# A change to a kernel

A Trainium2 kernel in raw Bass. Each change is traced through the code before it is run; then its result is given, and at the end why.

## The inputs

From the reference program:

~~~python
D_MODEL = 1024
BATCH = 1
SEQ = 256
DEPTH = 2
DEC_BATCH = 8
DEC_SEQ = 8
PAST_LEN = 2048
PAGE_SIZE = 128
BRANCH_WIDTH = D_MODEL // 2
N_BRANCH = 3
LRU_WIDTH = BRANCH_WIDTH
LRU_BLOCKS = 8
LRU_BLOCK = LRU_WIDTH // LRU_BLOCKS
CONV_WIDTH = 4
LRU_C = 8.0
MLA_HEADS = 8
QK_NOPE = 64
QK_ROPE = 32
QK_HEAD = QK_NOPE + QK_ROPE
V_HEAD = BRANCH_WIDTH // MLA_HEADS
Q_LORA = D_MODEL // 4
KV_LORA = D_MODEL // 4
ROPE_THETA = 10000.0
Q_BLOCK = 128
ATTN_SCALE = QK_HEAD ** -0.5
CHUNK = 128
SGU_WIDTH = BRANCH_WIDTH
SGU_GROUPS = 4
SGU_GROUP_DIM = SGU_WIDTH // SGU_GROUPS
D_FF = ((8 * D_MODEL + 3 * 256 - 1) // (3 * 256)) * 256
EPS = 1e-6
NEG_INF = -1e30
OFF_CQ = LRU_WIDTH
OFF_CKV = OFF_CQ + Q_LORA
OFF_KPE = OFF_CKV + KV_LORA
OFF_U = OFF_KPE + QK_ROPE
OFF_V = OFF_U + SGU_WIDTH
OFF_G = OFF_V + SGU_WIDTH
IN_WIDTH = OFF_G + N_BRANCH * D_MODEL
kernel_name = 'hybrid_rglru_mla_chunkmlp_decode_step'
~~~

The reference program's inputs, by name, type and shape:

~~~text
x_prompt: float32 [1, 256, 1024]
x_sample: float32 [8, 8, 1024]
cache_kv_latent: float32 [2, 160, 128, 256]
cache_k_rope: float32 [2, 160, 128, 32]
page_table: int32 [8, 16]
state_rglru_h: float32 [2, 8, 512]
state_rglru_conv: float32 [2, 8, 3, 512]
attn_norm: float32 [2, 1024]
w_in: float32 [2, 1024, 5152]
conv_w: float32 [2, 4, 512]
conv_b: float32 [2, 512]
lru_gate_a_w: float32 [2, 8, 64, 64]
lru_gate_a_b: float32 [2, 8, 64]
lru_gate_x_w: float32 [2, 8, 64, 64]
lru_gate_x_b: float32 [2, 8, 64]
lru_lambda: float32 [2, 512]
q_a_norm: float32 [2, 256]
w_uq: float32 [2, 256, 768]
kv_a_norm: float32 [2, 256]
w_ukv: float32 [2, 256, 1024]
q_nope_norm: float32 [2, 64]
q_rope_norm: float32 [2, 32]
k_nope_norm: float32 [2, 64]
k_rope_norm: float32 [2, 32]
sgu_ln_g: float32 [2, 512]
sgu_ln_b: float32 [2, 512]
sgu_w: float32 [2, 4, 128, 128]
sgu_b: float32 [2, 4, 128]
w_branch: float32 [2, 3, 512, 1024]
w_out: float32 [2, 1024, 1024]
ffn_norm: float32 [2, 1024]
w_gate: float32 [2, 1024, 2816]
w_up: float32 [2, 1024, 2816]
w_down: float32 [2, 2816, 1024]
~~~

## The kernel

This version passes the check below. Parts that the changes do not touch are left out, as marked.

~~~python
from contextlib import ExitStack
import numpy as np
import concourse.bass as bass
from concourse import mybir
DEPTH, D, SEQ, NB, NT = 2, 1024, 256, 8, 8
TS = NB * NT
T = SEQ + TS
KT = D // 128
H, DN, DR, DV = 8, 64, 32, 64
HT = H * NT
KVL = 256
PAGE, NPG, PAST, NPHYS = 128, 16, 2048, 160
NF = 2816 // 128
UNIT = 1024
SLOTS = 3
N_A, N_D, N_E, N_F, N_G = 19, 36, 8, 2 * NF, NF
UNITS = N_A + N_D + N_E + N_F + N_G
U_D, U_E, U_F, U_G = N_A, N_A + N_D, N_A + N_D + N_E, N_A + N_D + N_E + N_F
# ... lines 19 to 31 left out
MERGE = (0, 2, 1)
PAIR_BANK = (4, 6, 7, 5)
def _columns(parts):
    at, n = {}, 0
    for name, width in parts:
        at[name] = (n, n + width)
# ... lines 38 to 45 left out
def build_program(nc, ins, outs):
# ... lines 47 to 71 left out
    y2_hi, y2_lo = sb("y2_hi", [128, 4, T], f32r), sb("y2_lo", [128, 4, T], f32r)
# ... lines 73 to 106 left out
    ge = sb("ge", [128, 4, T], on=st3)
# ... lines 108 to 185 left out
        def at(self, l, n):
            return l * self.per_layer + (n + self.credit)
# ... lines 188 to 247 left out
    y2h = Signal("y2_hi_ready", 1)
    y2_ready = Signal("y2_ready", 1)
# ... lines 250 to 470 left out
    def _(pool):
# ... lines 472 to 496 left out
        for l in range(DEPTH):
# ... lines 498 to 553 left out
            for r in range(2):
                rows = slice(32 * r, 32 * r + 32)
# ... lines 556 to 616 left out
            def split_probabilities(q, k):
# ... lines 618 to 623 left out
                at, src = slice(4 * (k % 2), 4 * (k % 2) + 4), prob[:, 4 * k:4 * k + 4, :]
# ... lines 625 to 632 left out
            def rows_lo(q, m):
                pool.wait_ge(rows_hi.sem, rows_hi.at(l, q * (NPG // 2) + (m + 1)))
                pool.sem_inc(waits_passed, 1)
                at, src = slice(2 * (m % 2), 2 * (m % 2) + 2), slice(2 * (m % 4), 2 * (m % 4) + 2)
                nc.gpsimd.tensor_tensor(r_lo[:, at, :], rrow[:, src, :], f(r_hi[:, at, 0:KVL]), ALU.subtract).then_inc(rows_split.sem, 1)
            def sequence(b, par, values=True, last=False):
                for c in range(NCH):
# ... lines 640 to 645 left out
                    if c == 0 and isinstance(b, int) and b == 0:
                        pool.wait_ge(y2_ready.sem, y2_ready.at(l, 1))
# ... lines 648 to 685 left out
    def _(pe):
# ... lines 687 to 691 left out
        def tiles(out, slot, pairs, first=True, last=True):
            for n, (t, a_hi, a_lo) in enumerate(pairs):
                c = slice(128 * t, 128 * t + 128)
                for m, (w, a) in enumerate(((w_hi, a_hi), (w_hi, a_lo), (w_lo, a_hi))):
                    done = mm(out, w[:, slot, c], a, start=first and n == 0 and m == 0,
                              stop=last and n == len(pairs) - 1 and m == 2)
            return done
# ... lines 699 to 702 left out
        def unit_by_tiles(l, u, slot, bank, half):
            pe.wait_ge(lo_done.sem, lo_done.at(l, u + 1))
            pe.wait_ge(bank_free[bank].sem, banks.take(l, bank))
            for k in range(KT):
                pe.wait_ge(h_ready.sem, h_ready.at(l, half * KT + k + 1))
                done = tiles(PS[:, bank, 0:T], slot, [(k, h_hi[:, k, :], h_lo[:, k, :])], first=k == 0, last=k == KT - 1)
            done.then_inc(unit_done.sem, 1)
# ... lines 710 to 717 left out
        def project(l):
# ... lines 719 to 775 left out
            for j, b in enumerate((0, 1, 2, 7)):
                pe.wait_ge(bank_free[b].sem, banks.take(l, b))
                c = slice(32 + 128 * (j % 2), 160 + 128 * (j % 2))
# ... lines 779 to 790 left out
            grouped(PS[:, 6, 0:T], ones[:], [ge[:, j, :] for j in range(4)]).then_inc(var_mm.sem, 1)
# ... lines 792 to 847 left out
        def prompt_attention(l):
            def scores(h):
# ... lines 850 to 852 left out
                for qt, c0, n in ((0, 0, 128), (1, 128, 256)):
                    t = slice(128 * qt, 128 * qt + 128)
# ... lines 855 to 950 left out
        def sequence(l, b, par, tail=True, values=True, older=True):
            for p in range(NPG):
# ... lines 953 to 965 left out
                if tail and p == 11:
                    seq_max(l, b - 1, 4)
                if tail and p == 13:
# ... lines 969 to 977 left out
        def pages(l):
            for b in range(4):
                pe.wait_ge(bank_free[b].sem, banks.last(l, b))
            sequence(l, 0, 0, tail=False, values=False, older=False)
# ... lines 982 to 990 left out
        def pages_end_and_first_round(l):
# ... lines 992 to 1027 left out
            pe.wait_ge(y2_ready.sem, y2_ready.at(l, 1))
# ... lines 1029 to 1039 left out
        y_tiles = [(y0_hi, y0_lo), (y1_hi, y1_lo), (y2_hi, y2_lo)]
# ... lines 1041 to 1057 left out
        def ffn(l):
            def merged_product(m, ks):
                for k in ks:
                    if m == 0:
                        pe.wait_ge(mg.sem, mg.at(l, k + 1))
                    done = tiles(PS[:, m % 4, 0:T], (U_E + m) % SLOTS, [(k, mg_hi[:, k, :], mg_lo[:, k, :])],
                                 first=k == 0, last=k == KT - 1)
                return done
# ... lines 1066 to 1126 left out
    def _(act):
# ... lines 1128 to 1185 left out
        def project(l):
# ... lines 1187 to 1251 left out
            A(ge[:], va[:], ACT.Square).then_inc(gsq.sem, 1)
# ... lines 1253 to 1260 left out
            A(ge[:], ge[:], ACT.Tanh, scale=GELU_C).then_inc(gth.sem, 1)
# ... lines 1262 to 1274 left out
            A(ge[:], mu[:], ACT.Ln, bias=ones[:, 0:1])
# ... lines 1276 to 1282 left out
            A(ge[:], va[:], ACT.Square).then_inc(varsq.sem, 1)
# ... lines 1284 to 1287 left out
        def spatial_and_attention_inputs(l):
# ... lines 1289 to 1296 left out
            for r in (2, 3):
                rows = slice(32 * r, 32 * r + 32)
# ... lines 1299 to 1331 left out
        def prompt_attention(l):
# ... lines 1333 to 1346 left out
            A(ge[:], ua[:], ACT.Square).then_inc(gsq.sem, 1)
            for h in range(H):
                if h + 1 < H:
                    exps(h + 1)
                if h == 1:
                    act.wait_ge(garg.sem, garg.at(l, 2))
                    A(ge[:], ge[:], ACT.Tanh, scale=GELU_C).then_inc(gth.sem, 1)
                if h == 4:
                    act.wait_ge(sgu_y.sem, sgu_y.at(l, 2))
                    A(y2_hi[:], ge[:], ACT.Copy).then_inc(y2h.sem, 1)
# ... lines 1357 to 1376 left out
        def page_rows_hi(l, q, m):
# ... lines 1378 to 1380 left out
            at, src = slice(2 * (m % 2), 2 * (m % 2) + 2), slice(2 * (m % 4), 2 * (m % 4) + 2)
# ... lines 1382 to 1398 left out
        def sequence(l, b, par, tail=True, last=False):
# ... lines 1400 to 1402 left out
            for p in range(NPG):
# ... lines 1404 to 1414 left out
                if not tail and p in (4, 8):
                    split(l, U_D + p // 4 - 1)
                if not tail and p == 10:
# ... lines 1418 to 1422 left out
                if tail and p == 0:
                    seq_log(l, b - 1, 1 - par)
                if tail and p == 2:
                    seq_rs(l, b - 1, 1 - par)
                if tail and p == 14:
# ... lines 1428 to 1432 left out
        def pages(l):
            sequence(l, 0, 0, tail=False)
# ... lines 1435 to 1530 left out
    def _(dve):
# ... lines 1532 to 1538 left out
        def lo(out, whole, hi_):
            return V.tensor_tensor(out, whole, f(hi_), ALU.subtract)
        def over(t, n, at=1):
# ... lines 1542 to 1571 left out
        def project(l):
# ... lines 1573 to 1610 left out
            lo(cq_lo[:], cq[:], cq_hi[:]).then_inc(clo.sem, 1)
# ... lines 1612 to 1627 left out
            lo(lat_lo[:], lat[:], lat_hi[:]).then_inc(clo.sem, 1)
# ... lines 1629 to 1631 left out
            V.scalar_tensor_tensor(ge[:], ge[:], GELU_A, va[:], ALU.add, ALU.mult).then_inc(garg.sem, 1)
# ... lines 1633 to 1643 left out
            V.scalar_tensor_tensor(va[:], ge[:], 1.0, va[:], ALU.add, ALU.mult).then_inc(gelu.sem, 1)
# ... lines 1645 to 1653 left out
            for r in range(2):
                rows = slice(64 * r, 64 * r + 64)
# ... lines 1656 to 1660 left out
            V.tensor_tensor(mu[:], mu[:], ge[:], ALU.subtract).then_inc(lru_diff.sem, 1)
# ... lines 1662 to 1696 left out
        def spatial_and_attention_inputs(l):
# ... lines 1698 to 1702 left out
            lo(y0_lo[:], ti[:], y0_hi[:]).then_inc(y0_ready.sem, 1)
        def new_latent_lo(l):
            dve.wait_ge(latnew_ready.sem, latnew_ready.at(l, 1))
            low = latnew[TS:2 * TS, 0:KVL]
            lo(low, PS[TS:2 * TS, 2, 0:KVL], low).then_inc(latnew_ready.sem, 1)
# ... lines 1708 to 1715 left out
        def spatial_gelu(l, g):
            dve.wait_ge(gth.sem, gth.at(l, 2))
            V.scalar_tensor_tensor(ua[:, g, :], ge[:, g, :], 1.0, ua[:, g, :], ALU.add, ALU.mult)
        def spatial_gated(l, g):
            dve.drain()
            V.scalar_tensor_tensor(ge[:, g, :], ua[:, g, :], 0.5, va[:, g, :], ALU.mult, ALU.mult).then_inc(sgu_y.sem, 1)
        def prompt_attention(l):
# ... lines 1723 to 1747 left out
            V.scalar_tensor_tensor(ge[:], ge[:], GELU_A, ua[:], ALU.add, ALU.mult).then_inc(garg.sem, 1)
# ... lines 1749 to 1752 left out
            first, second = slice(0, 2), slice(2, 4)
# ... lines 1754 to 1762 left out
            pages_lo(l, 0, 0)
            normalised(5)
            normalised(6)
            masked_max(7)
            pair_lo(l, 0)
            normalised(7)
            pair_lo(l, 1)
            pages_lo(l, 0, 1)
            pair_lo(l, 2)
            pair_lo(l, 3)
        def pair_lo(l, j):
            dve.wait_ge(y1h.sem, y1h.at(l, j + 1))
            lo(y1_lo[:, j, 0:SEQ], PS[:, PAIR_BANK[j], 0:SEQ], y1_hi[:, j, 0:SEQ])
            release(PAIR_BANK[j])
        def pages_lo(l, b, c):
            dve.wait_ge(pt_hi.sem, pt_hi.at(l, b * NCH + (c + 1)))
            lo(lt_lo[:, c % 2].rearrange("p j (i c) -> p j i c", i=CHUNK), tpage[:, c % TBUF, :, 0:4].rearrange("p i j c -> p j i c"),
               lt_hi[:, c % 2, 0:4].rearrange("p j (i c) -> p j i c", i=CHUNK)).then_inc(pt_lo.sem, 1)
        def normed_scores(l, b, par, second):
            dve.wait_ge(s_rs.sem, s_rs.at(l, b + 1))
            half = NPG // 2
            at = slice(half, NPG) if second else slice(0, half)
            inv = kss[:, par, at].rearrange("p a (h o) -> p a h o", o=1).to_broadcast([128, half, H, NT])
            by_head = sraw[:, par, at].rearrange("p a (h t) -> p a h t", h=H)
            V.tensor_tensor(by_head, by_head, inv, ALU.mult)
        def with_rotary_scores(l, b, par, second):
            half = NPG // 2
            at = slice(half, NPG) if second else slice(0, half)
            dve.drain()
            V.tensor_tensor(sraw[:, par, at], sraw[:, par, at], srot[:, par, at], ALU.add)
        def rotary_scores(l, b, c, par):
            V.tensor_reduce(srot[:, par, 2 * c:2 * c + 2].rearrange("p v c -> p (v c)"),
                            PS[:, 6 - c % 2, 0:4 * HT].rearrange("p (s x) -> p x s", s=2), AX.X, ALU.add).then_inc(rot_added.sem, 1)
        def of_seq(t, b):
            return t[:, b, :] if isinstance(b, int) else t[:, bass.ds(b, 1), :].rearrange("p o c -> p (o c)")
        def halves_max(l, b, par):
            dve.drain()
            V.tensor_tensor(srot[:, par, 0:NPG // 2], sraw[:, par, 0:NPG // 2], sraw[:, par, NPG // 2:NPG], ALU.max)
        def page_max(l, b, par):
            dve.drain()
            V.tensor_reduce(m1[:], srot[:, par, 0:NPG // 2].rearrange("p a c -> p c a"), AX.X, ALU.max)
            dve.drain()
            V.tensor_tensor(m1[0:TS, :], m1[0:TS, :], of_seq(snew, b)[0:TS], ALU.max).then_inc(s_m1.sem, 1)
        def row_max(l, b, bank):
            dve.wait_ge(s_m1T.sem, s_m1T.at(l, b + 1))
            V.tensor_reduce(mx[0:HT, 0:1], PS[0:HT, bank, 0:128], AX.X, ALU.max)
            dve.drain()
            V.tensor_scalar_mul(mx[0:HT, 1:1 + HT], cst("ident")[0:HT, 0:HT], mx[0:HT, 0:1]).then_inc(s_diag.sem, 1)
        def shift(l, b, par, bank):
            dve.wait_ge(s_mb.sem, s_mb.at(l, b + 1))
            mb = PS[:, bank, 128:128 + HT]
            V.tensor_tensor(nope(par), nope(par), over(mb, NPG), ALU.subtract)
            if not (isinstance(b, int) and b == 0):
                dve.wait_ge(pv_mm.sem, pv_mm.at(l, b * NPG + (1 - NPG)))
            V.tensor_tensor(snp[:], of_seq(snew, b), mb, ALU.subtract).then_inc(s_sub.sem, 1)
        def copy_values(l, b):
            dve.wait_ge(pv_mm.sem, pv_mm.at(l, b * NPG + NPG))
            V.tensor_copy(olat[:], PS[:, 7, 0:ROW]).then_inc(s_ev.sem, 1)
        def normalise(l, b, bank):
            dve.wait_ge(s_l.sem, s_l.at(l, b + 1))
            V.reciprocal(linv[:], PS[:, bank, 320:322])
            dve.drain()
            V.tensor_scalar_mul(olat[:, 0:KVL], olat[:, 0:KVL], linv[:, 0:1]).then_inc(s_o.sem, 1)
        def keep(l, b, bank):
            dve.wait_ge(s_oT.sem, s_oT.at(l, b + 1))
            for k in range(2):
                last = V.tensor_copy(olatT[:, k, :, bass.ds(b * NT, NT)],
                                     PS[:, bank, 192 + 64 * k:256 + 64 * k].rearrange("p (h t) -> p h t", h=H))
            last.then_inc(s_done.sem, 1)
        def sequence(l, b, par, tail=True, older=True, last=False):
            for p in range(NPG):
                s = p % 2
                if p % CHUNK == 0:
                    if isinstance(b, int) and b == 0 and p == 0:
                        pass
                    elif p + CHUNK < NPG:
                        pages_lo(l, b, p // CHUNK + 1)
                    elif not last:
                        pages_lo(l, b + 1, 0)
                dve.wait_ge(pk_sq.sem, pk_sq.at(l, b * NPG + (p + 1)))
# ... lines 1843 to 1854 stand in the diff
                    normed_scores(l, b - 1, 1 - par, p == 5)
                if tail and p in (4, 6):
                    with_rotary_scores(l, b - 1, 1 - par, p == 6)
                if older and p == 7:
                    normalise(l, b - 3, 4)
                if tail and p == 7:
                    halves_max(l, b - 1, 1 - par)
                if tail and p == 9:
                    page_max(l, b - 1, 1 - par)
                if tail and p == 11:
                    row_max(l, b - 1, 4)
                if tail and p == 13:
                    shift(l, b - 1, 1 - par, 4)
        def pages(l):
            sequence(l, 0, 0, tail=False, older=False)
            sequence(l, 1, 1, older=False)
            sequence(l, 2, 0, older=False)
            with dve.Fori(0, (NB - 4) // 2) as i:
                sequence(l, 2 * i + 3, 1)
                sequence(l, 2 * i + 4, 0)
            sequence(l, NB - 1, 1, last=True)
        def branch(l, r, o):
            n, a = MERGE[o // 4], o % 4
            j = 3 * a + n
            if o % 2:
                dve.wait_ge(unit_done.sem, unit_done.at(l, U_D + ROUND * r + 12 + o // 2 + 1))
            else:
                dve.wait_ge(proj_mm.sem, proj_mm.at(l, 6 * r + o // 2 + 1))
            dve.wait_ge(gate_th.sem, gate_th.at(l, 12 * r + j + 1))
            if n == 0:
                V.scalar_tensor_tensor(acc[:, a, :], th[:, j, :], 1.0, PS[:, a, 0:T], ALU.add, ALU.mult)
                release(a)
            else:
                V.scalar_tensor_tensor(th[:, j, :], th[:, j, :], 1.0, PS[:, a, 0:T], ALU.add, ALU.mult)
                release(a)
                last = V.tensor_tensor(acc[:, a, :], acc[:, a, :], th[:, j, :], ALU.add)
                if n == MERGE[2]:
                    last.then_inc(mg_sum.sem, 1)
        def gate(l, r, j):
            dve.wait_ge(unit_done.sem, unit_done.at(l, U_D + ROUND * r + j + 1))
            V.tensor_tensor(th[:, j, :], PS[:, j % 4, 0:T], rb[:], ALU.mult).then_inc(z_scaled.sem, 1)
            release(j % 4)
        def merged_lo(l, k):
            dve.wait_ge(mgh.sem, mgh.at(l, k + 1))
            lo(mg_lo[:, k, :], acc[:, k % 4, :], mg_hi[:, k, :]).then_inc(mg.sem, 1)
        def pages_end_and_first_round(l):
            b = NB - 1
            copy_values(l, b - 2)
            split(l, U_D + 2)
            gate(l, 0, 0)
            normalise(l, b - 2, 4)
            for second in (False, True):
                normed_scores(l, b, 1, second)
                with_rotary_scores(l, b, 1, second)
            split(l, U_D + 3)
            gate(l, 0, 1)
            keep(l, b - 2, 4)
            halves_max(l, b, 1)
            page_max(l, b, 1)
            split(l, U_D + 4)
            gate(l, 0, 2)
            row_max(l, b, 5)
            split(l, U_D + 5)
            gate(l, 0, 3)
            shift(l, b, 1, 5)
            split(l, U_D + 6)
            gate(l, 0, 4)
            copy_values(l, b - 1)
            split(l, U_D + 7)
            gate(l, 0, 5)
            split(l, U_D + 8)
            normalise(l, b - 1, 4)
            gate(l, 0, 6)
            split(l, U_D + 9)
            keep(l, b - 1, 4)
            gate(l, 0, 7)
            split(l, U_D + 10)
            gate(l, 0, 8)
            split(l, U_D + 11)
            gate(l, 0, 9)
# ... lines 1935 to 1946 left out
            lo(y1_lo[:, :, SEQ:T], PS[:, 6, 0:4 * TS].rearrange("p (j t) -> p j t", j=4), y1_hi[:, :, SEQ:T]).then_inc(y1_ready.sem, 1)
# ... lines 1948 to 1968 left out
        def ffn(l):
# ... lines 1970 to 1980 left out
            def hidden(fi, c, i, step, gb, ub, s):
# ... lines 1982 to 1996 left out
                if isinstance(fi, int):
                    lo(hid_lo[:, fi, :], fhd[:, s, :], hid_hi[:, fi, :]).then_inc(hid.sem, 1)
                else:
                    lo(hid_lo[:, bass.ds(fi, 1), :].rearrange("p o t -> p (o t)"), fhd[:, s, :],
# ... lines 2001 to 2047 left out
def _layer_stream(p, l):
# ... lines 2049 to 2057 left out
    for r in range(2):
        for m in range(4 * r, 4 * r + 4):
            units.append(gates[:, m])
        part = br[4 * r:4 * r + 4][:, :, list(MERGE)].transpose(2, 0, 1, 3, 4).reshape(6, 2, 128, 4, 128)
        units.append(part.transpose(0, 2, 1, 3, 4).reshape(6, 128, 8, 128))
# ... lines 2063 to 2103 left out
def _spatial_small(w):
    o = np.zeros((128, 4, TS), w.dtype)
    for b in range(NB):
        r = slice(NT * b, NT * b + NT)
# ... lines 2108 to 2158 left out
~~~

## The check

Each version is built for the chip and then run in the instruction-level simulator with its race detector on. The run must end, and the outputs must be finite and agree with the reference within bounds. A version can fail by a data race, a semaphore race, a deadlock, NaN or inf, wrong values, a read of memory that it has not written, or a refusal by the build. The simulator fills memory that was never written with NaN and refuses most reads of bytes that still belong to an earlier tile. The race detector takes semaphore waits and drains, with what follows from them, as order. Queue order serves between TensorE's matmuls and transposes, except in the row-tile case below; on another engine it does not order a compute instruction's write after an earlier compute instruction's read, whatever the distance. It also counts as data races, when nothing orders them, two engines on one PSUM bank and 32-partition quadrant, reads included; two matmuls from different row tiles of one tiling mode into one bank and quadrant; and two Pool instructions in which different Q7 cores both read or both write the same 16 partitions, the cores being counted from each operand's start partition. A wait on an engine's compute instruction covers its earlier compute instructions. Most reads of SBUF or PSUM bytes last written under another tensor's name are refused, padding included.

## Change 1, to the kernel above

~~~diff
--- before.py
+++ after.py
@@ -1843,12 +1843,15 @@
                 V.tensor_reduce(kss[:, par, p, :], ksqp[:, s, :].rearrange("p (h c) -> p h c", h=H), AX.X, ALU.add).then_inc(pk_ss.sem, 1)
                 if p % CHUNK == 1:
                     rotary_scores(l, b, p // CHUNK, par)
-                if not tail and p in (4, 8):
+                if not tail and p in (1, 3):
+                    part = slice(p - 1, p + 1)
+                    dve.wait_ge(y2h.sem, y2h.at(l, 1))
+                    last = lo(y2_lo[:, part], ge[:, part], y2_hi[:, part])
+                    if p == 3:
+                        last.then_inc(y2_ready.sem, 1)
+                if not tail and p in (5, 9):
                     split(l, U_D + p // 4 - 1)
-                if not tail and p == 2:
-                    dve.wait_ge(y2h.sem, y2h.at(l, 1))
-                    lo(y2_lo[:], ge[:], y2_hi[:]).then_inc(y2_ready.sem, 1)
-                if not tail and p == 6:
+                if not tail and p == 7:
                     dve.wait_ge(sn_ready.sem, sn_ready.at(l, 1))
                     V.tensor_copy(snew[TS:2 * TS], snew[0:TS]).then_inc(sn_ready.sem, 1)
                 if tail and p in (3, 5):
~~~

### Trace

1. Diff, in order.
   - At p in (1, 3) of the sequence with `tail=False`, the `y2_lo` subtraction is done in two halves over `part`. It reads `ge` and `y2_hi`, waits on `y2h`, binds `last`, and increments `y2_ready` at p == 3 only.
   - The DVE `split` moves from p in (4, 8) to (5, 9).
   - The old one-piece `y2_lo` at p == 2 goes.
   - The `snew` copy moves from p == 6 to p == 7.

2. Halves. p = 1 gives `slice(0, 2)` and p = 3 gives `slice(2, 4)`, which together cover all four columns of `y2_lo[128, 4, T]`. The operands `ge[:, part]` and `y2_hi[:, part]` match in shape, [128, 2, T], in SBUF on the Vector engine. Legal.

3. Do both halves read finished data? ACT waits `sgu_y.at(l, 2)` before `A(y2_hi[:], ge[:], ACT.Copy).then_inc(y2h.sem, 1)`, and each half waits `y2h.at(l, 1)`. That wait covers the earlier DVE writes of `ge` as well, through ACT's `sgu_y` wait.

4. Is `y2_ready` still correct? `Signal("y2_ready", 1)` expects one increment per layer, and p == 3 gives one. It sits on the second half, and a wait on an engine's instruction covers the earlier half. Pool's `y2_ready.at(l, 1)` at b = 0, c = 0 now needs DVE to pass `pk_sq` 4 rather than 3. What Pool issues behind that wait, and what page 3's square needs, is left out, so no fault is shown there.

5. Splits: 5 // 4 - 1 = 0 and 9 // 4 - 1 = 1, the same units `U_D` and `U_D + 1` in the same order. The `snew` copy at p = 7 still comes before `page_max` of sequence 0, which runs at p = 9 of b = 1. Nothing opens from these moves in the printed lines.

6. Does the new name `last` collide? The function is `def sequence(l, b, par, tail=True, older=True, last=False)`, so `last` is its parameter. It is read at the loop head: `elif not last: pages_lo(l, b + 1, 0)`. The new `last = lo(...)` overwrites it with the object that `then_inc` is called on.

7. Run of `sequence(l, 0, 0, tail=False, older=False)`. `rotary_scores` fills `2 * c:2 * c + 2` at `p % CHUNK == 1`, so CHUNK here is 2 and NCH is 8.
   - p = 0: `pass`.
   - p = 1: `last` becomes an instruction.
   - p = 2, 4, ..., 12: `pages_lo(l, 0, 2)` to `pages_lo(l, 0, 7)`.
   - p = 3: `last` is rebound to the second half.
   - p = 14: 14 + 2 < 16 is false, so `elif not last` is reached. An instruction object is truthy unless its class says otherwise, so the branch is skipped and `pages_lo(l, 1, 0)` is never emitted.

8. What follows for `pt_lo`? Each `pages_lo` increments it once. Prompt attention gives c = 0 and 1 of b = 0; sequence 0 now gives c = 2 to 7, a total of 8. Sequence 1 begins at p = 0 with `pages_lo(l, 1, 1)`, so count 9 arrives with chunk 1's low part in `lt_lo[:, 1]`. `lt_lo[:, 0]` still holds chunk 6 of sequence 0. From there the count is one behind at every chunk.

9. Can the kernel run on? If ACT makes chunk 1's high part before page 0's square, count 9 lets TensorE take chunk 0 with a stale low part. If ACT makes it after, DVE waits on `pt_hi` 10 while page 16 waits on `pt_lo` 9: a stop at once. ACT's order and the TensorE wait are left out.

10. The end in the first case. Layer 0 should give 64 increments of `pt_lo` (8 sequences of 8 chunks); only 63 are emitted. At b = 7 the last is `pages_lo(l, 7, 7)` at p = 12, and p = 14 adds none under `last=True`. A consumer of chunk 7 that waits for 64 never passes, and DVE at p = 14 waits `pk_sq.at(l, 7 * NPG + 15)`, which comes from that product. Layer 1's increments lie behind DVE's stalled wait, so they cannot make up the shortfall.

11. Is a race met first? The `lt_lo` overwrites still follow DVE's `pk_sq` waits for the chunk that last used the slot, so none shows in the printed code.

12. Forecast: the shadowed `last` drops one chunk and its increment, and the waits on `pt_lo` cannot all be met. A hang is the first failure expected; stale low parts giving wrong values rank second, since the run would not reach its end.

Verdict before the run: it deadlocks (chance of passing: 4 in 100).

### Result

The version deadlocked.

~~~text
DeadlockException: Deadlock detected!
simulate(): machine quiescent with 11 timeline(s) still parked — deadlock:
  Core 0: ACT waits for PE, PE waits for DVE, DVE waits for ACT.
  The program has branches, so an instruction said to be still to come may never run.
  Core 0: ACT is stuck at I-16358 (EventSemaphore, just before kernel.py:1129): page_keys (Sem221) is 126 and must be >= 127. PE I-8841 (Matmult, kernel.py:911) would add 1, but comes 12 instructions after I-8829, where PE is stuck; 97 more instructions would add to it.
  Core 0: PE is stuck at I-8829 (EventSemaphore, just before kernel.py:911): pages_split (Sem220) is 63 and must be >= 64. DVE I-20305 (TensorTensor, kernel.py:1540) would add 1, but comes 559 instructions after I-19443, where DVE is stuck; 46 more instructions would add to it.
  Core 0: DVE is stuck at I-19443 (TensorReduce, kernel.py:1843): page_squared (Sem222) is 126 and must be >= 127. ACT I-16359 (Activation, kernel.py:1129) would add 1, but comes 1 instruction after I-16358, where ACT i
~~~

## Trying a fix

Steps 6, 7 and 10 found this fault. `pages_split` is the trace's `pt_lo`: 63 against the 64 PE needs. `page_keys` and `page_squared` both stand at 126 and must reach 127, which is 7 * 16 + 15, at p = 14 of the last sequence. Only the shadowing binding of `last` needs another name.

~~~diff
--- before.py
+++ after.py
@@ -1847,7 +1847,7 @@
                     part = slice(p - 1, p + 1)
                     dve.wait_ge(y2h.sem, y2h.at(l, 1))
-                    last = lo(y2_lo[:, part], ge[:, part], y2_hi[:, part])
+                    half_done = lo(y2_lo[:, part], ge[:, part], y2_hi[:, part])
                     if p == 3:
-                        last.then_inc(y2_ready.sem, 1)
+                        half_done.then_inc(y2_ready.sem, 1)
                 if not tail and p in (5, 9):
                     split(l, U_D + p // 4 - 1)
~~~

With `last` left as the parameter, p = 14 of sequence 0 emits `pages_lo(l, 1, 0)` again, so `pt_lo` gets 64 increments per layer. The halves, their `y2h` wait and the single `y2_ready` increment at p = 3 stay. What could still fail is the moved order: Pool's wait on `y2_ready` now clears later, and the splits and the `snew` copy come one page later, against waits in left-out lines. The printed lines show no cycle there. Chance of passing: 88 in 100.

The patched version passed the check.

The run confirms, in the simulator, that leaving `last` alone removes the hang; the patched version was not run on a chip. It cures the fault, adds no order, and keeps both halves and the moved splits and copy. The cause equates `pages_split` with `pt_lo` as fact, but the line that names that signal is left out, so this is likely only. No run tested the moves alone. The printed code shows no other place to mend.

## Why change 1 failed

The rule is Python's name binding, read from the code: a parameter assigned inside a function keeps the new value for the rest of that call, and `last` is tested again at p = 14. The old one-piece subtraction chained `.then_inc` and bound no name, so the flag stayed False in sequence 0. A chip would hang too, since the wait cannot be met (not run); the Trainium skill's "Debugging Trainium Hangs" lists unsatisfiable waits among the usual causes.

The trace in hindsight. Steps 6 and 7 decided it by finding the rebound parameter and running p = 14 by hand. Recounted, step 10's 64 due and 63 emitted hold (2 in prompt attention, 6 in sequence 0, 8 each in sequences 1 and 2, 32 in the two loop trips, 7 in the last), as do step 8's 8 before sequence 1 and step 4's `pk_sq` 4 against 3. Step 9 left two courses open because ACT's order and TensorE's wait were left out; the message settles the first, since the run reached the last sequence. Step 7's "truthy unless its class says otherwise" is settled by the missing increment. Step 4's doubt about the later `y2_ready` is settled for the simulator by the patched version, which keeps that placement. There sequence 1's first chunk has its own low part again, so step 9's stale one is gone.

To carry over. When a change adds a local name inside a function, check that name against the parameters and every later use in the same call, above all a flag tested again on a later loop trip.
